# A change to a kernel

A Trainium2 kernel in Tile. Each change is traced through the code before it is run; then its result is given, and at the end why.

## The inputs

From the reference program:

~~~python
D_MODEL = 2048
BATCH = 1
SEQ = 1024
DEPTH = 1
DEC_BATCH = 1
DEC_SEQ = 512
PAST_LEN = 128
N_MEM = 256
DIL_PAIRS = ((128, 1), (512, 4), (2048, 16))
N_DIL = 3
A_HEADS = 4
A_HD = 128
A_WIDTH = A_HEADS * A_HD
B_HEADS = 8
Q_LORA = 512
KV_LORA = 512
D_NOPE = 128
D_ROPE = 64
D_V = 128
B_WIDTH = B_HEADS * D_V
ROPE_BASE = 10000.0
Q_BLOCK = 128
C_HEADS = 4
C_HD = 128
C_WIDTH = C_HEADS * C_HD
D_MIX = A_WIDTH + B_WIDTH + C_WIDTH
N_BUCKETS = 32
MAX_DISTANCE = 1024
EPS = 1e-6
NEG = -1e30
IN_SIZES = (N_DIL * A_WIDTH, A_WIDTH, A_WIDTH, A_WIDTH,
            Q_LORA, KV_LORA, D_ROPE, B_WIDTH,
            C_WIDTH, C_WIDTH)
D_IN = sum(IN_SIZES)
kernel_name = 'hybrid_dilated_mla_memory_encoder'
_drawn_inputs = setup_inputs
def setup_inputs(seed: int = 0) -> dict:
    key = jax.random.key(seed)
    ks = jax.random.split(key, 16)
    def w(k, shape, fan_in):
        return jax.random.normal(k, shape, jnp.float32) * (fan_in ** -0.5)
    def gain(k, dim):
        return 1.0 + 0.01 * jax.random.normal(k, (DEPTH, dim), jnp.float32)
    return {
        'x_prompt': jax.random.normal(ks[0], (BATCH, SEQ, D_MODEL), jnp.float32),
        'x_sample': jax.random.normal(ks[1], (DEC_BATCH, DEC_SEQ, D_MODEL), jnp.float32),
        'mem_prompt': jax.random.normal(ks[2], (BATCH, N_MEM, D_MODEL), jnp.float32),
        'mem_sample': jax.random.normal(ks[3], (DEC_BATCH, N_MEM, D_MODEL), jnp.float32),
        'pre_gain': gain(ks[4], D_MODEL),
        'w_in': w(ks[5], (DEPTH, D_MODEL, D_IN), D_MODEL),
        'q_gain': gain(ks[6], Q_LORA),
        'w_uq': w(ks[7], (DEPTH, Q_LORA, B_HEADS * (D_NOPE + D_ROPE)), Q_LORA),
        'kv_gain': gain(ks[8], KV_LORA),
        'w_ukv': w(ks[9], (DEPTH, KV_LORA, B_HEADS * (D_NOPE + D_V)), KV_LORA),
        'mem_gain': gain(ks[10], D_MODEL),
        'w_mem_kv': w(ks[11], (DEPTH, D_MODEL, 2 * C_WIDTH), D_MODEL),
        'w_out': w(ks[12], (DEPTH, D_MIX, D_MODEL), D_MIX),
        'post_gain': gain(ks[13], D_MODEL),
        'rel_bias': 0.5 * jax.random.normal(ks[14], (N_BUCKETS, N_DIL * A_HEADS), jnp.float32),
    }
def setup_inputs(seed=0):
    import zlib
    import numpy as np
    out = dict(_drawn_inputs(seed))
    spreads = {}
    factors = {'pre_gain': 4.446, 'q_gain': 8.0, 'kv_gain': 8.0, 'mem_gain': 8.0, 'post_gain': 7.833}
    for name, (base, spread) in spreads.items():
        noise = np.random.default_rng([zlib.crc32(name.encode()), seed]).standard_normal(out[name].shape)
        drawn = base * np.exp(spread * noise) if base else spread * noise
        out[name] = __import__('jax').numpy.asarray(drawn.astype(out[name].dtype))
    for name, factor in factors.items():
        out[name] = (out[name] * factor).astype(out[name].dtype)
    return out
~~~

## The kernel

This version passes the check below. Parts that the changes do not touch are left out, as marked.

~~~python
from contextlib import ExitStack
import numpy as np
import concourse.bass as bass
import concourse.tile as tile
from concourse import mybir
from concourse.masks import make_identity
from concourse._compat import with_exitstack
F32 = mybir.dt.float32
F32R = mybir.dt.float32r
AF = mybir.ActivationFunctionType
ALU = mybir.AluOpType
AX = mybir.AxisListType
# ... lines 13 to 16 left out
P = 128
D = 2048
NC_D = D // P
T_P, T_S = 1024, 512
NT = T_P + T_S
# ... lines 22 to 50 left out
class Timeline:
    def __init__(self):
        self.at = {}
    def put(self, step, fn, *args):
        self.at.setdefault(step, []).append((fn, args))
    def run(self, step):
        for fn, args in self.at.pop(step, []):
            fn(*args)
@with_exitstack
def hybrid_layer(ctx: ExitStack, tc: tile.TileContext, x_prompt, x_sample, mem_prompt, mem_sample,
# ... lines 61 to 90 left out
    z_all = scratch("z", (NT, D))
    WO = [[scratch(f"wo{n}{cb}", (P, 8 * 512)) for n in range(4)] for cb in range(2)]
# ... lines 93 to 104 left out
    def f(ap):
        return ap.bitcast(F32)
# ... lines 107 to 111 left out
    tail = ExitStack()
    sp = tail.enter_context(pool(name="sp", bufs=4, side="right"))
    with ExitStack() as ph:
        ap = {}
        for names in (("A11", "A12"), ("S3", "S2")):
            ap.update(dict.fromkeys(names, ph.enter_context(pool(name="operands" + names[0], bufs=1))))
        rp = ph.enter_context(pool(name="ring", bufs=7))
        ap.update(dict.fromkeys(("A22", "S1", "S4"), ph.enter_context(pool(name="operands", bufs=1))))
        op = ph.enter_context(pool(name="weights", bufs=5))
        ep = ph.enter_context(pool(name="small", bufs=1))
        LEAD = 4
        steps, before, after = [], Timeline(), Timeline()
# ... lines 124 to 130 left out
            return sp.tile([P, 512], F32, tag="st", name="st")
        def store_parts(out, st, i):
            H = ep.tile([P, 512], F32R, tag="junk" + "vs"[i % 2], name="H")
            nc.scalar.copy(H, st)
# ... lines 135 to 137 left out
        def split_weights(shape, src, scale=1.0, engine=nc.vector):
            H = op.tile([P] + shape, F32R, tag="H", name="wH")
            L = op.tile([P] + shape, F32R, tag="L", name="wL")
            if scale == 1.0:
                nc.scalar.copy(H, src)
                engine.tensor_sub(L, src, f(H))
            else:
                nc.scalar.activation(H, src, AF.Copy, scale=scale)
                nc.vector.scalar_tensor_tensor(L, src, scale, f(H), op0=ALU.mult, op1=ALU.subtract)
            return H, L
        def row_squares(x, parts, ss):
            for i, k, engine in parts:
                junk = ep.tile([P, 512], F32, tag="junk" + engine, name="junk")
                v = x[:, i, 512 * k:512 * k + 512]
                if engine == "v":
                    nc.vector.scalar_tensor_tensor(junk, v, 1.0, v, op0=ALU.mult, op1=ALU.mult, accum_out=ss(i, k))
                else:
                    nc.scalar.activation(junk, v, AF.Square, accum_out=ss(i, k))
        def inverse_rms(rc, ss):
            nc.vector.tensor_reduce(rc, ss, axis=AX.X, op=ALU.add)
# ... lines 158 to 165 left out
        OPS = ("A11", "A12", "S3", "S2", "A22", "S1", "S4")
# ... lines 167 to 170 left out
        mem_tags = ("S3", "S2", "S1", "S4")
# ... lines 172 to 188 left out
        def mem_turn(c):
            k = c // 4
            if c % 4 == 0:
                mem["h", k] = [ap[mem_tags[k]].tile([P, 4, 512], F32R, tag=mem_tags[k] + x, name="m" + x) for x in "HL"]
            H, L = (t[:, c % 4, :] for t in mem["h", k])
# ... lines 194 to 198 left out
            nc.vector.scalar_tensor_tensor(L, pt, g, f(H), op0=ALU.mult, op1=ALU.subtract)
        def mem_squares(k):
            row_squares(mem["x", k], [(i, 0, "vs"[i % 2]) for i in range(4)], lambda i, _: mem["ss"][:, i, k:k + 1])
# ... lines 202 to 205 left out
        def mem_step(col, c):
            def prep():
                engine = nc.gpsimd if MP[0] <= c + col // 32 < MP[1] else nc.vector
                mem["op"].append(split_weights([512], mem["w", col, c // 4][:, c % 4, :], engine=engine))
            def run():
                if c == 0:
                    mem["acc"] = [product_bank() for _ in range(4)]
                wH, wL = mem["op"].pop(0)
                hH, hL = (t[:, c % 4, :] for t in mem["h", c // 4])
                for j, a in enumerate(mem["acc"]):
                    s = slice(P * j, P * j + P)
# ... lines 217 to 221 left out
        def mem_leave(col):
            for j, a in enumerate(mem["acc"]):
# ... lines 224 to 227 left out
                else:
                    nc.vector.tensor_scalar(st, a, mem["rc"][:, j:j + 1], None, op0=ALU.mult)
# ... lines 230 to 246 left out
        for c in range(NC_D):
            (after if c > 1 else before).put(c - (2 if c > 1 else LEAD), mem_turn, c)
# ... lines 249 to 252 left out
        for col in (0, 512):
            for c in range(NC_D):
                steps.append(mem_step(col, c))
# ... lines 256 to 258 left out
        def x_load(b, t, k):
            X[b, t, k] = ring("x", 2, 1024)
            t0 = 512 * b + 256 * t
            src = x_prompt[0, t0:t0 + 256] if t0 < T_P else x_sample[0, t0 - T_P:t0 - T_P + 256]
            nc.sync.dma_start(X[b, t, k], src[:, 1024 * k:1024 * k + 1024].rearrange("(i p) d -> p i d", p=P))
# ... lines 264 to 272 left out
        def x_turn(b, t, k, c, place):
# ... lines 274 to 281 left out
            for j in range(2):
                nc.vector.scalar_tensor_tensor(R[b, n][:, c + j, :], pt[:, 256 * j:256 * j + 256],
                                               gains["pre"][:, 8 * k + c + j:8 * k + c + j + 1], rows[b, t],
                                               op0=ALU.mult, op1=ALU.mult)
# ... lines 286 to 295 left out
        SUMS = {"S3": ("A11", "A21", -1), "S1": ("A21", "A22", 1), "S2": ("A22", "S3", -1), "S4": ("A12", "S2", -1)}
        def half(b, n, i):
            return R[b, n][:, 4 * i:4 * i + 4, :]
        def combine(b, n, place, i, engine):
# ... lines 300 to 304 left out
            elif n == "S3" or n == "S2":
                R[b, n] = R[b, place]
        def split_operand(b, n, i):
            if i == 0:
                A[b, n] = tuple(ap[n].tile([P, 8, 256], F32R, tag=n + x, name=n + x) for x in "HL")
            H, L = (t[:, 4 * i:4 * i + 4, :] for t in A[b, n])
            src = half(b, n, i)
            nc.scalar.copy(H, src)
            (nc.gpsimd if b and (n, i) in LP else nc.vector).tensor_sub(L, src, f(H))
        SUMS_W = {}
        def pair(b, col, dest, finish, scale=1.0):
# ... lines 316 to 328 left out
            def load_first():
                B["first"] = ring("w", 16, P)
                nc.sync.dma_start(B["first"], w_in[:, col:col + P].rearrange("(c p) n -> p c n", p=P))
# ... lines 332 to 350 left out
            def prep(j, i):
                if b and j < 2:
                    src = B["first"][:, 8 * j + 4 * i:8 * j + 4 * i + 4, :]
                elif j == 2:
# ... lines 355 to 358 left out
            def run(j, i):
                if i == 0:
                    M[j] = product_bank()[:, :256]
                wH, wL = parts.pop((j, i))
# ... lines 363 to 367 left out
            t_1, t_2 = slice(0, 256), slice(256, 512)
            def leave(j):
                add, sub = nc.vector.tensor_add, nc.vector.tensor_sub
                if j == 0:
                    O[1] = dest(1)
                    nc.scalar.copy(O[1][:, t_1], M[0])
                elif j == 1:
                    O[0] = dest(0)
                    add(O[0][:, t_1], O[1][:, t_1], M[1])
                elif j == 3:
                    add(O[1][:, t_1], O[1][:, t_1], M[3])
                    add(O[0][:, t_2], O[1][:, t_1], M[2])
                elif j == 5:
                    add(O[1][:, t_1], O[1][:, t_1], M[5])
                    add(O[1][:, t_2], O[0][:, t_2], M[5])
                    sub(O[0][:, t_2], O[0][:, t_2], M[4])
                    finish(0, O[0])
                elif j == 6:
                    add(O[1][:, t_1], O[1][:, t_1], M[6])
                    finish(1, O[1])
            if b == 0:
                before.put(t0 - 10, load, 0)
                before.put(t0 - 9, load, 1)
                for i in range(2):
                    before.put(t0 - 4 + i, t3, i)
                    after.put(t0 - 4 + i, t1, i)
                    after.put(t0 - 3 + i, t2, i)
                    after.put(t0 - 1 + i, t4, i)
                for k, at in ((2, 1), (0, 3), (1, 5)):
                    after.put(t0 + at, store_sums, k)
# ... lines 398 to 402 left out
            for j in range(7):
                for i in range(2):
                    steps.append((lambda j=j, i=i: prep(j, i), lambda j=j, i=i: run(j, i)))
                before.put(t0 + 2 * j + 2, leave, j)
        def store(out, b, kind="copy"):
            def finish(n, st):
                c = slice(512 * b, 512 * b + 512)
                if kind == "parts":
                    return store_parts((out[n][:P, c], out[n][P:, c]), st, n)
                if kind == "silu":
                    nc.scalar.activation(st, st, AF.Silu)
                nc.sync.dma_start(out[n][:, c], st)
            return finish
        def store_tokens(b, col):
            got = {}
            def turn(i):
# ... lines 419 to 423 left out
                nc.scalar.copy(st, pt)
                t0 = 512 * b + 256 * i
                nc.sync.dma_start(va[t0:t0 + 256, col:col + 256].rearrange("(q p) n -> p q n", p=P), st)
            def finish(n, st):
                got[n] = st
                if n:
                    for i in range(2):
                        before.put(now[0] + 2 + i, turn, i)
            return finish
        now = [0]
        def key_rope(b):
# ... lines 435 to 441 left out
            def prep(j, i):
                W = op.tile([P, 4, P], F32R, tag="H", name="rW")
                c = (0, 8, 8)[j] + 4 * i
                src = K["w"][:, c:c + 4, :]
                nc.scalar.copy(W[:, :, :64], src)
                nc.vector.tensor_sub(W[:, :, 64:], src, f(W[:, :, :64]))
                parts[j, i] = W
            def run(j, i):
                if j == i == 0:
                    K["acc"] = product_bank()
                W = parts.pop((j, i))
                for t, n in (((0, "A11"), (1, "S1")), ((0, "A12"),), ((1, "A22"),))[j]:
                    a = K["acc"][:, 256 * t:256 * t + 256]
                    hH, hL = A[b, n]
                    for c in range(4):
                        first, last = j == t == i == c == 0, (j, i, c) == (1 + t, 1, 3)
                        nc.tensor.matmul(a, lhsT=W[:, c, :], rhs=hH[:, 4 * i + c, :], start=first, stop=last,
                                         skip_group_check=True)
                        nc.tensor.matmul(a[:64], lhsT=W[:, c, :64], rhs=hL[:, 4 * i + c, :], start=False, stop=last,
                                         skip_group_check=True)
            def leave():
                low, st = stage()[:64], stage()[:64]
                nc.scalar.copy(low, K["acc"][64:])
# ... lines 465 to 468 left out
            for j in range(3):
                for i in range(2):
                    steps.append((lambda j=j, i=i: prep(j, i), lambda j=j, i=i: run(j, i)))
            before.put(t0 + 7, leave)
        CR, SQ = {}, {}
        def low_rank(b, kind, u):
# ... lines 475 to 478 left out
            def finish(n, st):
                low_rank_square(kind, st, u == n == 0)
                if u == n == 1:
                    before.put(now[0] + 4, low_rank_sums, kind)
                    before.put(now[0] + 8, low_rank_norm, b, kind)
            return dest, finish
        def low_rank_square(kind, s, first):
            if first:
                SQ[kind] = ep.tile([P, 512], F32, tag="sq", name="sq")
                nc.scalar.activation(SQ[kind], s, AF.Square)
            else:
                s2 = ep.tile([P, 512], F32, tag="junks", name="s2")
                nc.scalar.activation(s2, s, AF.Square)
                nc.vector.tensor_add(SQ[kind], SQ[kind], s2)
# ... lines 493 to 500 left out
        def low_rank_norm(b, kind):
# ... lines 502 to 505 left out
            for i in range(4):
                nc.vector.scalar_tensor_tensor(raw[:, i, :], raw[:, i, :], gains[kind][:, i:i + 1], pr, op0=ALU.mult,
                                               op1=ALU.mult)
# ... lines 509 to 548 left out
        def out_load(cb, c):
            WOT[cb, c] = t = ring("wo", 2, 1024)
            for k in range(2):
                r = 1024 * k + P * c
                nc.sync.dma_start(t[:, k, :], w_out[r:r + P, 1024 * cb:1024 * cb + 1024])
            if c % 4 == 0:
                WOT[cb, "t3"] = ring("wo3", 4, 512)
        def out_sums(cb, c, i):
            lo, hi = slice(0, 512), slice(512, 1024)
            t, t3 = WOT[cb, c], WOT[cb, "t3"][:, c % 4, :]
# ... lines 559 to 561 left out
            elif i == 1:
                sub(t[:, 0, lo], t[:, 0, hi], t[:, 0, lo])
            elif i == 2:
# ... lines 565 to 567 left out
        def out_store(cb, c):
            t = WOT.pop((cb, c))
            for n, src in ((0, t[:, 0, :512]), (1, t[:, 0, 512:]), (3, t[:, 1, :512])):
                nc.sync.dma_start(WO[cb][n][:, 512 * c:512 * c + 512], src)
            if c % 4 == 3:
                nc.sync.dma_start(WO[cb][2][:, 512 * c - 1536:512 * c + 512], WOT[cb, "t3"].rearrange("p c n -> p (c n)"))
        WOT = {}
        AT={"A11": 2, "A12": 4, "S3": 6, "S2": 8, "A22": 13, "S1": 15, "S4": 17}
        LP=(("A12",1),("S3",1),("S2",1),("A22",1),("S1",1))
        AL={"A11": -5, "A12": -3, "S3": 0, "S2": 2, "A22": 8, "S1": 9, "S4": 11}
        def quarters(b, at, place, kept):
            for t in range(2):
                load, squares, inverse, turn, pace = at[t]
                for k in range(2):
                    before.put(load, x_load, b, t, k)
                    for i in range(2):
                        before.put(squares + pace * (2 * k + i) // 4, x_squares, b, t, k, i)
# ... lines 585 to 600 left out
        sums(0, 0, {"S3": 22, "S1": 24, "S2": 25, "S4": 27}, {"S3": "A11", "S1": "A21", "S2": "A11", "S4": "A12"},
             1)
        operands(0, 0, {"A11": 19, "A12": 20, "S3": 23, "S2": 26, "S1": 28, "S4": 32, "A22": 35})
        for b in range(3):
# ... lines 605 to 612 left out
            for u in range(6):
                pair(b, C_AQ + 256 * u, plain, store(qaT[2 * u:2 * u + 2], b), -A_SCALE)
            for u in range(2):
                pair(b, C_XQ + 256 * u, plain, store(xqT[2 * u:2 * u + 2], b, "parts"), A_SCALE)
            for u in range(2):
                pair(b, C_AV + 256 * u, plain, store_tokens(b, 256 * u))
            for u in range(2):
                pair(b, C_AG + 256 * u, plain, store(agT[2 * u:2 * u + 2], b, "silu"))
            for u in range(4):
                pair(b, C_BG + 256 * u, plain, store(bgT[2 * u:2 * u + 2], b, "silu"))
            for u in range(2):
                pair(b, C_XG + 256 * u, plain, store(xgT[2 * u:2 * u + 2], b, "silu"))
            for u in range(2):
                pair(b, C_AK + 256 * u, plain, store(kaT[2 * u:2 * u + 2], b))
# ... lines 627 to 643 left out
            if b < 2:
                quarters(b + 1, [(s, s + 5, s + 9, s + 14, 4) for s in (end - 9 * 14, end - 6 * 14)], place_ring, True)
                s = end - 56
                HL, HC, HS, pace = ((6,7,8,20),(12,16,20,26),(16,20,24,30),2)
                for n, at in zip(("A11", "A21", "A22", "A12"), HL):
                    before.put(s + at, h_load, b + 1, n)
                places = {"S3": "A11", "S1": "A21", "S2": "A22", "S4": "A12"}
# ... lines 651 to 656 left out
        n_steps, ready = len(steps), 0
        with tc.manual_schedule(engines=IN_ORDER):
            for t in range(-LEAD, n_steps):
                now[0] = t
                before.run(t)
                while ready < min(n_steps, t + (2 if t < 20 else LEAD) + 1):
# ... lines 663 to 666 left out
                after.run(t)
        now[0] = n_steps
        last_leave = lambda rest=before, at=n_steps: rest.run(at)
    with ExitStack() as ph:
# ... lines 671 to 680 left out
        def fetch_c(kind, s):
            CN[kind, s] = []
            for c in range(0, 4, 2):
# ... lines 684 to 686 left out
                CN[kind, s].append(raw)
        def split_c(kind, s, engine):
            H, L = halves(cp.tile([P, 2, 4, 512], F32R, tag="c", name="c"))
            for i, raw in enumerate(CN[kind, s]):
                c = slice(2 * i, 2 * i + 2)
                nc.scalar.copy(H[:, c, :], raw)
                engine.tensor_sub(L[:, c, :], raw, f(H[:, c, :]))
            CN[kind, s] = (H, L)
        W, RAW = {}, {}
# ... lines 696 to 703 left out
        def split_w(key):
            H = lp.tile([P, 4, P], F32R, tag="sH", name="sH", bufs=2)
            L = lp.tile([P, 4, P], F32R, tag="sL", name="sL", bufs=2)
            nc.scalar.copy(H, RAW[key])
            nc.vector.tensor_sub(L, RAW[key], f(H))
            W[key] = (H, L)
        def up_block(kind, key, s, out, scale):
            wH, wL = W[key]
            H, L = CN[kind, s]
# ... lines 713 to 717 left out
            def leave_rotated():
                x = vp.tile([P, 2, 512], F32, tag="vH", name="qrx", bufs=3)
                nc.vector.tensor_scalar(x[:, 0, :], a, scale, None, op0=ALU.mult)
# ... lines 721 to 723 left out
                rotated.append((x, out, s))
            def leave():
                if key[0] == "qr":
                    return leave_rotated()
                st = sp.tile([P, 512], F32, tag="st", name="lst", bufs=2)
                if scale is None:
                    nc.vector.tensor_copy(st, a)
                else:
                    nc.vector.tensor_scalar(st, a, scale, None, op0=ALU.mult)
# ... lines 733 to 735 left out
        def load_tables():
            for p0 in (0, 512):
                TB.append(tp.tile([P, 2, 512], F32, tag="vL", name="qrt", bufs=2))
# ... lines 739 to 741 left out
            st = sp.tile([P, 512], F32, tag="st", name="qrst", bufs=2)
# ... lines 743 to 752 left out
        def key_rope(s):
            x = KR.pop(s)
            nc.vector.tensor_mul(x, x, TB[s % 2])
            nc.vector.tensor_add(x[:, 0, :], x[:, 0, :], x[:, 1, :])
            H = f32r(x[:, 1, :])
            nc.scalar.copy(H, x[:, 0, :])
            nc.vector.tensor_sub(x[64:, 0, :], x[64:, 0, :], f(H[64:]))
            nc.scalar.copy(H[64:], x[64:, 0, :])
# ... lines 761 to 769 left out
        def v_split(g):
            H = vp.tile([P, 4, 256], F32R, tag="vH", name="vH", bufs=3)
            L = tp.tile([P, 4, 256], F32R, tag="vL", name="vL", bufs=2)
            for c in range(0, 4, 2):
                nc.scalar.copy(H[:, c:c + 2, :], RAW["v", g, c])
                nc.vector.tensor_sub(L[:, c:c + 2, :], RAW["v", g, c], f(H[:, c:c + 2, :]))
            W["v", g] = (H, L)
        def v_block(g, t):
            wH, wL = W["v", g]
            H, L = CN["kv", t // 4]
            a = bank()
            for tt in range(2):
                s = slice(P * ((t + tt) % 4), P * ((t + tt) % 4) + P)
# ... lines 783 to 787 left out
                st = sp.tile([P, 2, 256], F32, tag="st", name="lstv", bufs=2)
# ... lines 789 to 794 left out
        for h in range(8):
            units.append(("q", ("qn", h), uq[:, :, 192 * h:192 * h + P], qnT[h], B_SCALE))
        for h in range(4):
            units.append(("q", ("qr", h), tuple(uq[:, :, 192 * i + P:192 * i + 192] for i in (2 * h, 2 * h + 1)),
                          qrT[h], B_SCALE))
        for h in range(8):
            units.append(("kv", ("kn", h), ukv[:, :, 256 * h:256 * h + P], knT[h], None))
# ... lines 802 to 821 left out
        for g in range(4):
            early.put(n_up + 6 * g - 6, v_fetch, g)
            early.put(n_up + 6 * g - 2, v_split, g)
            for t in range(0, NT // P, 2):
                main.append((v_block, (g, t)))
# ... lines 827 to 834 left out
        def dil_plan(r, g):
# ... lines 836 to 842 left out
            for res in range(d):
                for q in range(L // P):
# ... lines 845 to 850 left out
                    plan.append((res * L + P * q, ks, (b0, b0 + sum(k[1] for k in ks))))
# ... lines 852 to 872 left out
        def stats(r, h):
            if (r, h // 2) not in ST:
                ST[r, h // 2] = {n: ap_.tile([P, 3, 8, 2], F32, tag=n, name=n, bufs=2) for n in ("nm", "den")}
            return ST[r, h // 2]
        def dil_scores(r, h, g, i):
# ... lines 878 to 890 left out
            pt = ap_.tile([P, (256, 192, 128)[g]], F32, tag=f"dp{g}", name="dp", bufs=16)
            st = stats(r, h)
            nm, den = (st[x][:, g, i, h % 2:h % 2 + 1] for x in ("nm", "den"))
            nc.vector.tensor_tensor_reduce(out=pt[:, :n], in0=sc[:, :n], in1=bias, scale=1.0, scalar=3e38,
                                           op0=ALU.add, op1=ALU.min, accum_out=nm)
# ... lines 896 to 905 left out
        def merge_logs(r, pair):
# ... lines 907 to 909 left out
            ls = ap_.tile([P, 3, 8, 2], F32, tag="ls", name="ls")[:, :, :n, :]
# ... lines 911 to 914 left out
        def merge_rows(r, pair):
# ... lines 916 to 920 left out
            for g in range(3):
                p = slice(32 * g, 32 * g + 2)
                for i0 in range(0, n, 4):
# ... lines 924 to 926 left out
                    nc.scalar.copy(res_view(rows[p], g, r, i0), as_res(pr[:2], g, r))
            st["rows"] = rows
        def merge_weights(r, pair):
# ... lines 930 to 934 left out
            al = ap_.tile([P, 24, 3, 2], F32, tag="al", name="al")[:, :w]
            M = ap_.tile([P, 24, 2], F32, tag="am", name="am")[:, :w]
            for j in range(3):
                p = slice(32 * j, 32 * j + 2)
# ... lines 939 to 961 left out
            cf = ap_.tile([P, 3, 8, 2], F32, tag="cf", name="cf", bufs=2)[:, :, :n, :]
# ... lines 963 to 967 left out
        def dil_v(r, h, g):
# ... lines 969 to 971 left out
            v = ap_.tile([P, (9, 12, 8)[g], P], F32, tag=f"dv{g}", name="dv")
# ... lines 973 to 992 left out
        def tile_scale(r, h, g, i):
            b0, b1 = dil_plan(r, g)[i][2]
            pt = PR[r, h, g, i][:, :b1 - b0]
            nc.vector.tensor_scalar(pt, pt, ST[r, h // 2]["cf"][:, g, i, h % 2:h % 2 + 1], None, op0=ALU.mult)
        def tile_turn(r, h, g, i):
# ... lines 998 to 1000 left out
            sT = ap_.tile([P, 256], F32, tag="dpt", name="dpt", bufs=4)
# ... lines 1002 to 1005 left out
            if all(m == P for _, m, _ in ks):
                nc.scalar.copy(sT[:, :P * len(ks)], pp[:, :P * len(ks)])
            else:
                for j, (k0, m, vc) in enumerate(ks):
                    nc.scalar.copy(sT[:m, P * j:P * j + P], pp[:m, P * j:P * j + P])
            XP[r, h, g, i] = sT
        def tile_sum(r, h, g, i, n, key, last):
            ks = dil_plan(r, g)[i][1]
            t0, T = REQS[r]
            if n == 0:
                ACC[key] = bank()
                if key[2:] == ("near", 0):
                    GT[r, h] = ap_.tile([P, T_P], F32, tag="dg", name="dg")[:, :T]
# ... lines 1019 to 1024 left out
            sT = XP.pop((r, h, g, i))
# ... lines 1026 to 1030 left out
            if key[2] == "near":
                s = key[3]
                if s == 0:
                    OUT[r, h] = ap_.tile([P, T_P], F32, tag="dy", name="dy", bufs=2)[:, :T]
                nc.vector.tensor_copy(OUT[r, h][:, 512 * s:512 * s + 512], acc)
            else:
# ... lines 1037 to 1039 left out
                if key[3] + 4 == T // P:
                    nc.vector.tensor_mul(y, y, GT.pop((r, h)))
# ... lines 1042 to 1055 left out
        before, after = Timeline(), Timeline()
# ... lines 1057 to 1060 left out
        for k in range(5):
# ... lines 1062 to 1067 left out
            if k:
# ... lines 1069 to 1074 left out
                for i, it in enumerate(items):
# ... lines 1076 to 1078 left out
                    after.put(at, tile_sum, *it)
# ... lines 1080 to 1091 left out
        with tc.manual_schedule(engines=IN_ORDER):
            early.run(0)
            leave = last_leave
            for t in range(n_main):
                if t == 1:
                    tail.close()
                    tail = ExitStack()
                    sp = tail.enter_context(pool(name="lst", bufs=2, side="right"))
                    ap_ = ph.enter_context(pool(name="ap", bufs=1))
# ... lines 1101 to 1108 left out
                while rotated:
                    early.put(t + 2, finish_rotated, *rotated.pop())
# ... lines 1111 to 1114 left out
                after.run(t)
            last_leave = leave
    with ExitStack() as ph:
# ... lines 1118 to 1121 left out
        def bank(tag, bufs=1):
# ... lines 1123 to 1128 left out
        def fetch(r, h, n, queue=nc.sync):
            t0, T = REQS[r]
            c = slice(t0, t0 + T)
# ... lines 1132 to 1135 left out
            elif n == "r":
# ... lines 1137 to 1141 left out
        def split(r, h, n, engine=nc.gpsimd):
            T = REQS[r][1]
            x = RW.pop((r, h, n))
            H = parts[n].tile([P, T_P], F32R, tag="H", name=n + "H")[:, :T]
            L = parts[n].tile([P, T_P], F32R, tag="L", name=n + "L")[:, :T]
            nc.scalar.copy(H, x)
# ... lines 1148 to 1156 left out
        def scores(r, h, qb, qt):
            t0, T = REQS[r]
            s0 = 512 * qb + P * qt
            qs = slice(s0, s0 + P)
# ... lines 1161 to 1163 left out
            for i, (a, b) in enumerate(pairs):
                for kb in range(T // 512):
                    c = slice(512 * kb, 512 * kb + 512)
# ... lines 1167 to 1176 left out
        def normalise(u):
            nm, pt = NM.pop(u), PT[u]
            nc.vector.reciprocal(nm[:, 1:2], nm[:, 1:2])
            nc.vector.tensor_scalar(pt, pt, nm[:, 1:2], None, op0=ALU.mult)
        def turn(u, kc):
# ... lines 1182 to 1184 left out
            H = bp.tile([P, 512], F32R, tag="pH", name="pH", bufs=4)
            nc.scalar.copy(H, pp)
            return pp, H
        def rest(pp, H):
# ... lines 1189 to 1192 left out
        def weigh(u, kc, H, L):
# ... lines 1194 to 1200 left out
            vs = slice(P * kc, P * kc + P)
            for i, (a, b) in enumerate(((vH, H), (vL, H), (vH, L))):
                nc.tensor.matmul(o, lhsT=a[:, vs], rhs=b, start=(kc == 0 and i == 0), stop=(kc == n - 1 and i == 2))
            if kc == n - 1:
                def leave():
                    c = slice(t0 + 512 * qb, t0 + 512 * qb + 512)
                    y = sp.tile([P, 512], F32, tag="y", name="y")
                    nc.vector.tensor_mul(y, o, GT.pop(u))
# ... lines 1209 to 1211 left out
        def fetch_gate(u):
            r, h, qb = u
            c = slice(REQS[r][0] + 512 * qb, REQS[r][0] + 512 * qb + 512)
# ... lines 1215 to 1232 left out
        def mem_scores(r, h, qb, qt):
# ... lines 1234 to 1242 left out
            def later():
                nc.vector.reciprocal(nm[:, 1:2], nm[:, 1:2])
                nc.vector.tensor_scalar(pt, pt, nm[:, 1:2], None, op0=ALU.mult)
            return later
        mem_gate = {}
        def mem_gates(r, h, qb):
            c = slice(REQS[r][0] + 512 * qb, REQS[r][0] + 512 * qb + 512)
            mem_gate[r, h, qb] = xc.tile([P, 512], F32, tag="xg", name="xg")
            nc.sync.dma_start(mem_gate[r, h, qb], xgT[h][:, c])
        def mem_turn(r, h, qb, kc):
# ... lines 1253 to 1256 left out
            nc.scalar.copy(s[:, 0], pp)
            XM[r, h, qb, "T", kc] = s
            return lambda: nc.vector.tensor_sub(s[:, 1], pp, f(s[:, 0]))
        def mem_out(r, h, qb):
# ... lines 1261 to 1267 left out
            c = slice(t0 + 512 * qb, t0 + 512 * qb + 512)
            y = xc.tile([P, 512], F32, tag="xy", name="xy")
            nc.vector.tensor_mul(y, o, mem_gate.pop((r, h, qb)))
# ... lines 1271 to 1273 left out
        for n in range(len(groups) + 1):
# ... lines 1275 to 1279 left out
            if old:
                if not new:
                    mem_items.append((lambda: None, ()))
                mem_items.append((mem_out, old))
# ... lines 1284 to 1287 left out
        for j, hd in enumerate(heads[1:], 1):
            first = 4 * next(i for i, u in enumerate(units) if u[:2] == hd)
            n = 4 * REQS[heads[j - 1][0]][1] // 512
            n_at = AT[hd[0] if j != 8 else 0]
            for x, o in zip("kqrv", n_at[1:]):
                prep.put(max(0, first - n + o + n_at[0]), fetch, *hd, x)
                prep.put(first - n + o, split, *hd, x)
        first = 4 * next(i for i, u in enumerate(units) if u[0] == 1)
        prep.put(first - 9, fetch_key_rope, 1)
        with tc.manual_schedule(engines=IN_ORDER):
# ... lines 1298 to 1300 left out
            for n in "kqrv":
                split(0, 0, n, nc.gpsimd if n == "v" else nc.vector)
            last_leave()
            low.close()
            tail.close()
            low, tail = ExitStack(), ExitStack()
            sp = tail.enter_context(pool(name="late", bufs=2, side="right"))
# ... lines 1308 to 1310 left out
            n_steps = 4 * len(units) + 6
# ... lines 1312 to 1314 left out
            for t in range(n_steps):
# ... lines 1316 to 1318 left out
                fn, args = mem_items[t - M0] if 0 <= t - M0 < len(mem_items) else (lambda: None, ())
                later = fn(*args)
                if fn is mem_scores and args[3] == 1:
                    n = groups.index(args[:3]) + 1
                    if n < len(groups):
                        mem_fetch(*groups[n])
                if fn is mem_scores and args[3] == 3:
                    mem_gate_of.append(args[:3])
                if mem_gate_of and (fn is mem_out or mem_gate_of[0] == groups[0]):
                    g = mem_gate_of.pop()
                    mem_gates(*g)
                    if g[2] == 0:
                        mem_values(*g[:2])
                if u:
                    S, nm = scores(*u, k)
                chunks = []
                if old:
                    n = REQS[old[0]][1] // P
                    for kc in range(j % 4 * n // 4, (j % 4 + 1) * n // 4):
                        chunks.append((old, kc) + turn(old, kc))
                if u:
                    exps(u + (k,), S, nm)
                if later and fn is mem_turn:
                    later = later() and None
                prep.run(t)
                chunks = [(o, kc) + rest(pp, H) for o, kc, pp, H in chunks]
                if t and (t - 1) // 4 < len(units):
                    normalise(units[(t - 1) // 4] + ((t - 1) % 4,))
                if later:
                    later()
                if u and k == 3:
                    fetch_gate(u)
                for c in waiting:
                    last_leave = weigh(*c)
                    if last_leave and t < n_steps - 1:
                        last_leave()
                waiting = chunks
    with ExitStack() as ph:
        wp = ph.enter_context(pool(name="w_raw", bufs=4))
        hp = ph.enter_context(pool(name="w_parts", bufs=3))
        yp = ph.enter_context(pool(name="y_raw", bufs=6))
        zp = ph.enter_context(pool(name="z_out", bufs=4))
        slots = {0: ph.enter_context(pool(name="slot0", bufs=1))}
        gp = ph.enter_context(pool(name="stats", bufs=1))
        LEAD, HT, NQ = 2, 768, 6
        before, after = Timeline(), Timeline()
        A, RAW, WR, WS, BK, AT_, Z = {}, {}, {}, {}, {}, {}, {}
        S2 = gp.tile([P, 2 * NQ, 4], F32, name="zss")
        INV = gp.tile([P, 2 * NQ], F32, name="zinv")
        rooted = gp.tile([P, 2 * NQ], F32, name="zroot")
        part = {n: [scratch(f"z{n}{cb}", (HT, 512)) for cb in range(2)] for n in "aUW"}
        s2_raw = scratch("s2raw", (8 * P, HT))
        def y_load(n, c):
            t, k = {"A11": (0, 0), "A12": (0, 1), "A21": (1, 0), "A22": (1, 1)}[n]
            i = 8 * k + c
            RAW[n, c] = yp.tile([P, HT], F32, tag="y", name="y")
            nc.sync.dma_start(RAW[n, c], yT[i][:, HT * t:HT * t + HT])
        def y_sum(out, x, y, c, sign=-1, at=None):
            o = RAW[at or y, c]
            (nc.gpsimd.tensor_add if sign > 0 else nc.gpsimd.tensor_sub)(o, RAW[x, c], RAW[y, c])
            RAW[out, c] = o
        def y_split(n, slot, c, engine=nc.vector):
            A[n, c] = slots[slot].tile([P, 2, HT], F32R, tag=f"s{slot}{c}", name=n)
            H, L = A[n, c][:, 0], A[n, c][:, 1]
            nc.scalar.copy(H, RAW[n, c])
            engine.tensor_sub(L, RAW[n, c], f(H))
        def s2_store(c):
            nc.gpsimd.dma_start(s2_raw[P * c:P * c + P, :], RAW["S2", c])
        def s2_load(c):
            RAW["S2", c] = yp.tile([P, HT], F32, tag="y", name="y")
            nc.sync.dma_start(RAW["S2", c], s2_raw[P * c:P * c + P, :])
        def w_source(j, cb, c):
            if j in (0, 1, 6):
                r = P * c + 1024 * (j > 0)
                col = 1024 * cb + 512 * (j == 6)
                return w_out[r:r + P, col:col + 512]
            return WO[cb][{2: 2, 3: 0, 4: 1, 5: 3}[j]][:, 512 * c:512 * c + 512]
        def w_load(s):
            j, cb, c = order[s]
            WR[s] = wp.tile([P, 512], F32, tag="w", name="w")
# ... lines 1399 to 1410 stand in the diff
        def product(s, q):
            j, cb, c = order[s]
            if c == 0 and FIRST[j] == j:
                BK[q] = ps.tile([P, 512], F32, tag="acc", name="acc")
# ... lines 1415 to 1421 stand in the diff
            x, y = (x_prompt, y_prompt) if t0 < T_P else (x_sample, y_sample)
# ... lines 1423 to 1429 stand in the diff
            nc.sync.dma_start(g, bass.AP(tensor=post_gain.tensor, offset=post_gain.offset + 512 * k, ap=[[0, P], [1, 512]]))
            Z["gain", k] = g
# ... lines 1432 to 1441 stand in the diff
            if j < 2:
                st = ap_.tile([P, 512], F32, tag=f"a{q}", name="z")
                nc.scalar.copy(st, BK[q])
            else:
                part_in = Z["a" if j in (3, 4, 6) else "W" if j == 2 else "U", cb, q]
                st = part_in if j in KEPT else zp.tile([P, 512], F32, tag="z", name="z")
                nc.vector.tensor_add(st, part_in, BK[q])
            if j in (0, 3, 4):
                nc.sync.dma_start(part[{0: "a", 4: "U", 3: "W"}[j]][cb][P * q:P * q + P, :], st)
            Z["left", s, q] = st
        def squares_of(s):
            j, cb, c = order[s]
            if j in KEPT:
# ... lines 1455 to 1499 stand in the diff
        for s in range(n_steps):
            before.put(max(s - 5, -8 + s // 2), w_load, s)
            before.put(s - LEAD, w_split, s)
        for c in range(8):
            for n, slot, first in (("A11", 0, at[0, 0, c]), ("A12", 1, at[1, 0, c])):
                before.put(first - 4, y_load, n, c)
                before.put(first - 2, y_split, n, slot, c)
            s = at[1, 0, 6] + 9 * c // 4
            for n in ("A11", "A21", "A22"):
                before.put(s, y_load, n, c)
            before.put(s + 2, y_sum, "S3", "A11", "A21", c, -1, "A11")
# ... lines 1511 to 1534 stand in the diff
                before.put(at[j, cb, 2], load_gain, k)
# ... lines 1536 to 1547 stand in the diff
                    last_leave()
                if t == 0:
                    low.close()
                    tail.close()
                    for s in (1, 2):
                        slots[s] = ph.enter_context(pool(name=f"slot{s}", bufs=1))
                    ap_ = ph.enter_context(pool(name="a_in", bufs=1))
                    ps = ph.enter_context(pool(name="ps4", bufs=8, space=PSUM))
                before.run(t)
                if 0 <= t < n_steps - 8:
                    c = order[t][2]
                    for q in range(NQ):
                        product(t, q)
                        if c == 7:
                            leave(t, q)
                    if c == 7:
                        squares_of(t)
                after.run(t)
            for t in range(n_steps - 7, n_steps + 20):
                before.run(t)
            done = None
            for q in range(NQ):
# ... lines 1570 to 1582 stand in the diff
def kernel(**inputs):
    import concourse.bacc as _bacc
    import concourse.tile as _tile
    from concourse import mybir as _mybir
    from concourse.bass_utils import run_bass_kernel_spmd as _run
    nc = _bacc.Bacc("TRN2", target_bir_lowering=False, num_devices=1)
    arrays, args = {}, []
    given = [(n, np.ascontiguousarray(inputs[n])) for n in _INS]
    given += list(zip(("onehot", "rope_tab", "flip"), shape_constants()))
    for name, a in given:
        arrays[f"in_{name}_dram"] = a
        args.append(nc.dram_tensor(f"in_{name}_dram", a.shape, _mybir.dt.from_np(a.dtype), kind="ExternalInput").ap())
    for i, (shape, dtype) in enumerate(_OUTS):
        dt = _mybir.dt.from_np(np.dtype(dtype))
        args.append(nc.dram_tensor(f"out_{i}_dram", shape, dt, kind="ExternalOutput").ap())
    with _tile.TileContext(nc) as tc:
        hybrid_layer(tc, *args)
    r = _run(nc, [arrays], core_ids=[0])
    return tuple(r.results[0][f"out_{i}_dram"] for i in range(len(_OUTS)))
~~~

## The check

Each version is built for the chip and then run in the instruction-level simulator with its race detector on. The run must end, and the outputs must be finite and agree with the reference within bounds. A version can fail by a data race, a semaphore race, a deadlock, NaN or inf, wrong values, a read of memory that it has not written, or a refusal by the build. The simulator fills memory that was never written with NaN and refuses most reads of bytes that still belong to an earlier tile. Tile gives a tile its slot at its first write; tiles of one tag take their slots in the order in which the code first writes them, while other ready work may be reordered; a deadlock over slots is found when the kernel is built.

## Change 1, to the kernel above

~~~diff
--- before.py
+++ after.py
@@ -1399,12 +1399,16 @@
             nc.sync.dma_start(WR[s], w_source(j, cb, c))
         def w_split(s):
             j, cb, c = order[s]
-            if s >= n_steps - 8:
-                t = slots[1].tile([P, 2, 512], F32R, tag=f"s1{c}", name="wHL")
+            if s < n_steps - 5:
+                t = hp.tile([P, 2, 512], F32R, tag="w", name="wHL")
+                t = t[:, 0], t[:, 1]
+            elif s < n_steps - 3:
+                t = slots[1].tile([P, 2, 512], F32R, tag=f"s1{s - n_steps + 11}", name="wHL")
+                t = t[:, 0], t[:, 1]
             else:
-                t = hp.tile([P, 2, 512], F32R, tag="w", name="wHL")
-            nc.scalar.copy(t[:, 0], WR[s])
-            nc.vector.tensor_sub(t[:, 1], WR.pop(s), f(t[:, 0]))
+                t = [yp.tile([P, 512], F32R, tag="y", name="w" + n) for n in "HL"]
+            nc.scalar.copy(t[0], WR[s])
+            nc.vector.tensor_sub(t[1], WR.pop(s), f(t[0]))
             WS[s] = t
         OPS = ("A11", "A12", "S3", "S1", "S2", "A22", "S4")
         FIRST = {0: 0, 1: 0, 2: 2, 3: 4, 4: 4, 5: 2, 6: 4}
@@ -1415,7 +1419,7 @@
             y, w = A[OPS[j], c], WS[s]
             t = slice(P * q, P * q + P)
             for x, (a, b) in enumerate(((0, 0), (1, 0), (0, 1))):
-                nc.tensor.matmul(BK[q], lhsT=y[:, a, t], rhs=w[:, b], start=(c == 0 and x == 0 and FIRST[j] == j),
+                nc.tensor.matmul(BK[q], lhsT=y[:, a, t], rhs=w[b], start=(c == 0 and x == 0 and FIRST[j] == j),
                                  stop=(c == 7 and x == 2), skip_group_check=True)
         def rows_of(t, q):
             t0 = HT * t + P * q
@@ -1423,7 +1427,13 @@
             t0 -= 0 if t0 < T_P else T_P
             return x[0, t0:t0 + P], y[0, t0:t0 + P]
         def load_part(n, cb, q):
-            Z[n, cb, q] = ap_.tile([P, 512], F32, tag=f"a{q}", name="z" + n)
+            if n == "a" or (n, cb) == ("U", 1):
+                Z[n, cb, q] = ap_.tile([P, 512], F32, tag=f"a{q}", name="z" + n)
+            else:
+                if (n, cb) == ("W", 0):
+                    Z["row", q] = slots[1].tile([P, 1536], F32, tag=f"s1{q}", name="row")
+                o = {("U", 0): 0, ("W", 0): 512, ("W", 1): 1024}[n, cb]
+                Z[n, cb, q] = Z["row", q][:, o:o + 512]
             nc.sync.dma_start(Z[n, cb, q], part[n][cb][P * q:P * q + P, :])
         def load_gain(k):
             g = gp.tile([P, 512], F32, tag="gain", name="gain")
@@ -1432,10 +1442,10 @@
         def squares(t, q, k, src):
             junk = gp.tile([P, 512], F32, tag="junk", name="junk")
             nc.scalar.activation(junk, src, AF.Square, accum_out=S2[:, NQ * t + q, k:k + 1])
-        def gain(t, q, k, st, store=True):
+        def gain(q, k, st):
             nc.vector.tensor_mul(st, st, Z["gain", k])
-            if store:
-                nc.sync.dma_start(z_all[HT * t + P * q:HT * t + P * q + P, 512 * k:512 * k + 512], st)
+        def z_store(q, k, st):
+            nc.sync.dma_start(z_all[P * q:P * q + P, 512 * k:512 * k + 512], st)
         KEPT = {1: (0, 0), 6: (0, 1), 2: (1, 1), 5: (1, 0)}
         def leave(s, q):
             j, cb, c = order[s]
@@ -1455,45 +1465,65 @@
                 t, h = KEPT[j]
                 for q in range(NQ):
                     squares(t, q, 2 * cb + h, Z["left", s, q])
-                    after.put(s + 1, gain, t, q, 2 * cb + h, Z["left", s, q])
+                    after.put(s + 1, gain, q, 2 * cb + h, Z["left", s, q])
+                    if t == 0 and (cb, h) != (1, 1):
+                        after.put(s + 2, z_store, q, 2 * cb + h, Z["left", s, q])
         def inverse(t, q, n):
             s = slice(NQ * t + q, NQ * t + q + n)
             nc.vector.tensor_reduce(rooted[:, s], S2[:, s, :], axis=AX.X, op=ALU.add)
             nc.scalar.activation(rooted[:, s], rooted[:, s], AF.Sqrt, bias=eps, scale=1.0 / D)
             nc.vector.reciprocal(INV[:, s], rooted[:, s])
+        def first_load(q):
+            r = slice(P * q, P * q + P)
+            if q % 2:
+                n, tiles = 2, [yp.tile([P, 768], F32, tag="y", name="row") for _ in range(4)]
+            else:
+                n, tiles = 1, [slots[1].tile([P, 1536], F32, tag=f"s1{6 + i}", name="row") for i in range(2)]
+            pieces = []
+            for i in range(n):
+                u = slice(1536 // n * i, 1536 // n * (i + 1))
+                z, x = tiles[2 * i:2 * i + 2]
+                nc.sync.dma_start(z, z_all[r, u])
+                nc.sync.dma_start(x, rows_of(0, q)[0][:, u])
+                pieces.append((z, x, u))
+            rest = zp.tile([P, 512], F32, tag="z", name="rest")
+            nc.sync.dma_start(rest, rows_of(0, q)[0][:, 1536:])
+            Z["first", q] = pieces + [(Z["left", at[6, 1, 7], q], rest, slice(1536, 2048))]
+        def first_rows(q):
+            for z, x, u in Z["first", q]:
+                nc.vector.scalar_tensor_tensor(z, z, INV[:, q:q + 1], x, op0=ALU.mult, op1=ALU.add)
+        def first_store(q):
+            for z, x, u in Z.pop(("first", q)):
+                nc.sync.dma_start(rows_of(0, q)[1][:, u], z)
         COLS = ((0, 1024, 0), (1536, 2048, 1024))
-        def finish_load(t, q, tags):
-            z, x = (slots[int(n[1])].tile([P, 1536], F32, tag=n, name="tail") for n in tags)
-            rest = yp.tile([P, 512], F32, tag="y", name="rest")
-            r = slice(HT * t + P * q, HT * t + P * q + P)
+        def x_load(q):
+            Z["x", q] = x = slots[2].tile([P, 1536], F32, tag=f"s2{q}", name="x")
             for a, b, o in COLS:
-                nc.sync.dma_start(z[:, o:o + b - a], z_all[r, a:b])
-                nc.sync.dma_start(x[:, o:o + b - a], rows_of(t, q)[0][:, a:b])
-            nc.sync.dma_start(rest, rows_of(t, q)[0][:, 1024:1536])
-            if t == 0:
-                st = zp.tile([P, 512], F32, tag="z", name="zr")
-                nc.sync.dma_start(st, z_all[r, 1024:1536])
-                Z["own", t, q] = st
-            Z["fin", t, q] = z, x, rest
-        def finish(t, q, split=False):
-            z, x, rest = Z.pop(("fin", t, q))
-            own, v = Z.pop(("own", t, q)), INV[:, NQ * t + q:NQ * t + q + 1]
-            out = rows_of(t, q)[1]
+                nc.sync.dma_start(x[:, o:o + b - a], rows_of(1, q)[0][:, a:b])
+        def rest_load(i):
+            t = slots[2].tile([P, 3, 512], F32, tag=f"s2{6 + i}", name="rest")
+            for k in range(3):
+                Z["rest", 3 * i + k] = t[:, k]
+                nc.sync.dma_start(t[:, k], rows_of(1, 3 * i + k)[0][:, 1024:1536])
+        def finish(q, own, split=False):
+            z, x, rest, v, out = Z["row", q], Z["x", q], Z["rest", q], INV[:, NQ + q:NQ + q + 1], rows_of(1, q)[1]
             stt = nc.vector.scalar_tensor_tensor
             if split:
                 u = slice(1024, 1536)
                 nc.scalar.activation(z[:, u], z[:, u], AF.Copy, scale=v)
                 nc.gpsimd.tensor_add(z[:, u], z[:, u], x[:, u])
+                u = slice(0, 1024)
+                stt(z[:, u], z[:, u], v, x[:, u], op0=ALU.mult, op1=ALU.add)
+                nc.sync.dma_start(out[:, :1024], z[:, u])
                 stt(own, own, v, rest, op0=ALU.mult, op1=ALU.add)
                 nc.sync.dma_start(out[:, 1024:1536], own)
-                u = slice(0, 1024)
-                stt(z[:, u], z[:, u], v, x[:, u], op0=ALU.mult, op1=ALU.add)
+                nc.sync.dma_start(out[:, 1536:], z[:, 1024:])
             else:
+                stt(z, z, v, x, op0=ALU.mult, op1=ALU.add)
+                for a, b, o in COLS:
+                    nc.sync.dma_start(out[:, a:b], z[:, o:o + b - a])
                 stt(own, own, v, rest, op0=ALU.mult, op1=ALU.add)
                 nc.sync.dma_start(out[:, 1024:1536], own)
-                stt(z, z, v, x, op0=ALU.mult, op1=ALU.add)
-            for a, b, o in COLS:
-                nc.sync.dma_start(out[:, a:b], z[:, o:o + b - a])
         order = [(j, cb, c) for js in ((0, 1), (4, 3, 6), (2, 5)) for cb in range(2) for j in js for c in range(8)]
         n_steps = len(order)
         at = {x: i for i, x in enumerate(order)}
@@ -1511,24 +1541,24 @@
             before.put(s + 2, y_sum, "S1", "A21", "A22", c, 1, "A21")
             before.put(s + 2, y_sum, "S2", "A22", "S3", c)
             before.put(s + 2, s2_store, c)
-            before.put(s + 3, y_split, "S2", 2, c)
-            before.put(s + 3, y_split, "S1", 0, c)
+            before.put(s + 4, y_split, "S2", 2, c)
+            before.put(s + 4, y_split, "S1", 0, c)
             s = at[4, 0, 0] + 2 + 3 * c // 2
             before.put(s, y_load, "A12", c)
             before.put(s, s2_load, c)
             before.put(s + 2, y_sum, "S4", "A12", "S2", c)
-            before.put(s + 3, y_split, "S4", 1, c)
+            before.put(s + 4, y_split, "S4", 1, c)
             s = at[4, 1, 0] + 2 + 2 * c
             before.put(s, y_load, "A11", c)
             before.put(s, y_load, "A21", c)
             before.put(s + 2, y_sum, "S3", "A11", "A21", c)
-            before.put(s + 3, y_split, "S3", 2, c)
-            s = at[3, 1, 7] + 3 + c
+            before.put(s + 4, y_split, "S3", 2, c)
+            s = at[3, 1, 3] + 3 * c // 2
             before.put(s, y_load, "A22", c)
             before.put(s + 2, y_split, "A22", 0, c)
         for cb in range(2):
             for q in range(NQ):
-                before.put(at[4, cb, 1 + q // 2], load_part, "a", cb, q)
+                before.put(at[4, cb, 3 + q // 2], load_part, "a", cb, q)
                 before.put(at[2, cb, 4 + q // 2], load_part, "W", cb, q)
                 before.put(at[5, cb, 1], load_part, "U", cb, q)
             for j, k in ((1, 2 * cb), (6, 2 * cb + 1), (2, 2 * cb + 1), (5, 2 * cb)):
@@ -1536,12 +1566,12 @@
         s = at[2, 0, 0]
         before.put(s + 1, inverse, 0, 0, NQ)
         for q in range(NQ):
-            tags = [f"s1{2 * (q % 4) + i}" for i in range(2)]
-            before.put(s + 1 + 2 * q, finish_load, 0, q, tags)
-            before.put(s + 4 + 2 * q, finish, 0, q)
-            tags = [f"s2{2 * (q % 4) + i}" for i in range(2)]
-            if q < 4:
-                before.put(at[5, 1, 0] + 2 + q, finish_load, 1, q, tags)
+            before.put(s + 1 + 7 * q // 2, first_load, q)
+            before.put(s + 5 + 7 * q // 2, first_rows, q)
+            before.put(s + 6 + 7 * q // 2, first_store, q)
+            before.put(at[2, 1, 2] + q, x_load, q)
+        for i in range(2):
+            before.put(at[5, 1, 1], rest_load, i)
         with tc.manual_schedule(engines=IN_ORDER):
             for t in range(-8, n_steps - 7):
                 if t == -2:
@@ -1570,13 +1600,11 @@
                 for t in range(n_steps - 8, n_steps):
                     product(t, q)
                 leave(n_steps - 1, q)
-                Z["own", 1, q] = st = Z["left", n_steps - 1, q]
-                squares(1, q, 2, st)
-                gain(1, q, 2, st, False)
+                own = Z["left", n_steps - 1, q]
+                squares(1, q, 2, own)
+                gain(q, 2, own)
                 inverse(1, q, 1)
-                finish(1, q, q == NQ - 1)
-                if q < 2:
-                    finish_load(1, q + 4, [f"s2{2 * q + i}" for i in range(2)])
+                finish(q, own, q == NQ - 1)
 _INS = ['x_prompt', 'x_sample', 'mem_prompt', 'mem_sample', 'pre_gain', 'w_in', 'q_gain', 'w_uq', 'kv_gain', 'w_ukv',
         'mem_gain', 'w_mem_kv', 'w_out', 'post_gain', 'rel_bias']
 _OUTS = [((1, T_P, D), 'float32'), ((1, T_S, D), 'float32')]
~~~

### Trace

**Step 1. Hunks in order.**
- `w_split`: s < n_steps-5 uses `hp` tag w; the next two use `slots[1]` tags s16 and s17; the last three use two `yp` tiles each.
- `product`: rhs becomes `w[b]`.
- `load_part`: "a" and ("U",1) stay in `ap_`. The others become slices of `Z["row", q]`, tag s1q.
- `gain`/`z_store`: split apart. `squares_of` stores only the t == 0 blocks other than (1,1), two steps later.
- `first_load`/`first_rows`/`first_store` replace the t = 0 finish, using s16/s17, `yp`, `zp` and the kept "left" tile.
- `x_load`, `rest_load`: `slots[2]`, tags s20..s27. `finish` takes new arguments and order.
- Schedule: splits go to +4, A22 loads move earlier, "a" loads are two steps later, and new puts are added.
- Tail loop: no more `finish_load`.

**Step 2. Step numbers.** `order` gives n_steps = 112. The starts are (0,0)=0, (1,0)=8, (0,1)=16, (1,1)=24, (4,0)=32, (3,0)=40, (6,0)=48, (4,1)=56, (3,1)=64, (6,1)=72, (2,0)=80, (5,0)=88, (2,1)=96, (5,1)=104. The main loop runs t = -8..104 with products up to 103. `before.run` for 105..131 follows, then products 104..111 for each q.

**Step 3. Weight parts.** Split s runs at t = s-2. In `hp` (3 bufs), s = 104, 105, 106 are written at 102, 103, 104 and reuse the slots of 101, 102, 103. At t = 104 product 103 has already been issued, so its release does not depend on later work. s = 107 gives tag index 107-112+11 = 6, and 108 gives 7. s = 109..111 take six `yp` tiles, exactly bufs=6. Each is 2048 B in a 3072 B slot. These must outlive the whole tail, so every other y tile has to be gone by t = 109; step 5 counts that. `w[b]` is H for b=0 and L for b=1 in all three forms, each [P,512] F32R. Both are written by `nc.scalar.copy` and `tensor_sub` before the product.

**Step 4. Row tiles on slot 1.** Does S4 still occupy s1q? OPS[6] is S4, last read at 72+c. Rows are created at 84 + q//2 by ("W",0), and ("U",0) follows at 89, so the name exists. ("W",1) fills offset 1024 at 100..102. KEPT maps j=5, cb=0 to k=0 (offset 0), j=2, cb=0 to k=1 (512), and j=2, cb=1 to k=3 (1024). That matches `COLS`. The k=2 block is ("U",1), the `own` tile. All 1536 columns are written before `finish`.

**Step 5. Occupancy of `yp` in code order.**
- First group: c loads three tiles at 14 + 9c//4 (14,16,18,20,23,25,27,29). One goes at +2 and two at +4. At 16 the count is 2+3 = 5. At 18 the split of c=0 and the sum of c=1 were put earlier than the load of c=2, again 5. At 25 and 29 it is 5. It is empty after 33, and the A12 loads ended at split 13.
- S4: loads at 34,35,37,38,40,... take two each. The count is 4 at 35, 5 at 38 and 5 at 41, with the last split at 48.
- S3 (loads 58..72 by 2) holds 3 at its peak. A22 (loads 67,68,70,71,73,74,76,77, freed at +2) holds 2. The total is at most 5.
- Odd `first_load` calls come at 84, 91 and 98 with four tiles each; their stores are at 89, 96 and 103.
- The weights start at 107 with nothing live.

No point needs a seventh slot, so no wait depends on later code.

**Step 6. Splits against old readers.** S1 c into s0c at 18+9c//4: A11 is last read at 16+c, and 18 > 16, 24 > 19, 33 > 23 hold. S2 c is ready at 33 for c=7 and needed at 39. S4 c=7 is split at 48 and needed at 55; its slot's A12 was last read at 31. S3 c is split at 62+2c, after S2's last read at 56+c, and c=7 at 76 precedes 87. A22 c is split at 69+3c//2, after S1's last read at 64+c: 69 > 64, 73 > 67, 79 > 71. It is needed from 88.

**Step 7. The `ap_` tiles a{q}.** j=1, cb=0 leaves at 15, gain after 16, `z_store` after 17; the next tile is at 23. j=1, cb=1 leaves at 31, store after 33, next load at 35. j=6, cb=0 leaves at 55, store after 57, next load at 59. Those two loads are the reason for the moved put, and each comes after the store in code. j=6, cb=1 leaves at 79 and gain runs after 80. The tile stays live until `first_store(5)` at 103, and ("U",1) loads at 105. Nothing overwrites it in between, because the W and other U parts no longer use `ap_`.

**Step 8. First half rows.** `inverse(0,0,6)` runs at 81, after the squares of step 79. Loads are at 81,84,88,91,95,98, rows at 85,88,92,95,99,102, stores at 86,89,93,96,100,103. Even q uses s16/s17: S4's c=6,7 were read by 79, q=0 is stored at 86 before 88, and q=2 at 93 before 95. q=4 is stored at 100, before split 107 at t=105. `z_all` columns 0..1535 are blocks k=0,1,2, all stored by `z_store`; k=3 is the kept tile with `rest` from 1536:. Odd pieces are 0:768 and 768:1536, each with its own x. The `zp` tiles of j=3,4 ended at 71, and at most two `rest` tiles live in four bufs. Reading `z_all` after its stores is a DRAM dependency that Tile tracks as a tile access; `scratch` itself is left out.

**Step 9. Second half inputs.** `x_load(q)` at 98+q writes s2q. S3 c=q was last read at 96+q, already issued. `rest_load` at 105 writes s26/s27, last read at 102 and 103. Three 512-wide pieces are 6144 B, equal to [P,2,768]. Indices 3i+k cover 0..5 and columns 1024:1536 match `own`.

**Step 10. Gain and tail.** Gain k=3 for j=2, cb=1 runs in `after.run(104)`; its single buffer is reloaded for k=2 at 106. Every `gain` call has the new three arguments. S2 columns 0,1,3 of the second half are squared before their gain, and column 2 in the tail before `inverse(1,q,1)`. In the `split` case ACT and GpSimd work on z 1024:1536 and Vector on 0:1024, all SBUF. The three outputs cover 0:1024, 1024:1536 and 1536:2048. GpSimd touches no PSUM, as the Trainium skill's PSUM page requires.

**Step 11. Weighing.** No pool is added and no slot grows. The riskiest new access is the six-tile use of `yp` by the last weights, with the kept j=6 tile beside it. It is closed by `first_store` at s + 6 + 7*q//2 = 103 for q=5, ahead of 105 and 107. No fault was met, so the forecast is a pass. The remaining doubt lies in omitted lines such as `scratch`.

Verdict before the run: it passes the check (chance of passing: 90 in 100).

### Result

The version passed the check. It also gave the right result on a Trainium2 chip.

## Why change 1 passed

A near version deadlocked:

~~~text
DeadlockException: Deadlock detected!
Tile za_31760 (needed by I-31761, InstDMACopy from kernel.py::1437) is waiting for a slot of tag 'a0' of pool 'a_in' (bufs=1); all of that tag's slots are held by z_31675.
If the tiles on a line above must be live at the same time, raise bufs= for their tag or give some of them another tag.
  line 1626, in kernel: with _tile.TileContext(nc) as tc:
~~~

From that version to this one:

~~~diff
--- before.py
+++ after.py
@@ -1559,5 +1559,5 @@
         for cb in range(2):
             for q in range(NQ):
-                before.put(at[4, cb, 1 + q // 2], load_part, "a", cb, q)
+                before.put(at[4, cb, 3 + q // 2], load_part, "a", cb, q)
                 before.put(at[2, cb, 4 + q // 2], load_part, "W", cb, q)
                 before.put(at[5, cb, 1], load_part, "U", cb, q)
~~~

The tightest place is tag `a{q}` of pool `a_in`, which has one buffer. For j=1, cb=1 the tile leaves at step 31. `gain` runs in `after.run(32)`, and the new `z_store` runs in `after.run(33)`, because it is put at s + 2. The "a" part for cb=0 takes the same slot. The line `before.put(at[4, cb, 3 + q // 2], load_part, "a", cb, q)` places that at 35 to 37, after the store in code.

In the near version the index is `1 + q // 2`, so q=0 and q=1 load in `before.run(33)`, ahead of `after.run(33)`. Both DMAs are issued through `nc.sync`, and `manual_schedule` covers the loop. The load waits for a slot whose last reader stands behind it. The message agrees: `za` needs `a0`, held by `z_31675`, likely the step 31 tile of q=0. The cb=1 load at 57 against the store after 57 (leave at 55) would meet the same fault (not run); at 59 it clears.

The rule comes from the code and the message: in a one-buffer tag, when the old tile's last reader and the new tile's first write are issued on one manually ordered queue, the reader must stand before the write.

The trace in hindsight. The forecast was right. Step 7 decides it: it lists "store after 33, next load at 35" and "store after 57, next load at 59", and calls those loads the reason for the moved put; the near version's message bears this out. Step 11 ranks the six `yp` tiles as riskiest; their count of at most 5 before step 107 recounts correctly. Step 8 rested on the left-out `scratch` for the order of `z_all` stores and loads; the passing run settles that for the simulator, and the correct chip run shows no harm there.

To carry over. When a store out of a single-buffer tile is moved to a later step of a manually ordered schedule, compare its step, and its before or after phase, with the next first write of that tag for every q and cb.
